# Conditioned transformer layer with mixed token branches and routed expert blocks

A Trainium2 kernel in raw Bass, and a series of changes to it. Each change is traced through the code, then its result is given.

Five engine programs run side by side and are ordered only by counting semaphores. A first part computes the modulation, the projections, the mixing branches and the router tables; a second part loops over expert blocks 0 to `last_b`. For each block Pool gathers rows of `h2_d` into `xg`, the tensor engine transposes them through banks 6 and 7, `up` accumulates in banks 0 to 3, and the vector and scalar engines apply the gated activation. `down` then accumulates in banks 4 and 5, `evac_y` scales that result into the single buffer `y_sb`, and Pool scatters `y_sb` to `ys_d`. Progress is counted by semaphores such as `w2_used` (four per `down`), `b_yev` (one per `evac_y`) and `b_sca` (sixteen per scatter).

## The inputs

The reference program's inputs, by name, type and shape:

~~~text
x: float32 [1, 512, 1024]
c: float32 [1, 1024]
w_mod: float32 [1, 1024, 6144]
b_mod: float32 [1, 6144]
norm1_g: float32 [1, 1024]
w_in: float32 [1, 1024, 2048]
conv_w: float32 [1, 31, 256]
conv_b: float32 [1, 256]
conv_norm_g: float32 [1, 256]
conv_norm_b: float32 [1, 256]
rel_bias: float32 [32, 4]
pool_w: float32 [1, 4, 64, 64]
pool_scale: float32 [1, 256]
sgu_norm_g: float32 [1, 256]
sgu_norm_b: float32 [1, 256]
sgu_w: float32 [1, 4, 128, 128]
sgu_b: float32 [1, 4, 128]
mix_out_g: float32 [1, 1024]
w_out: float32 [1, 1024, 1024]
norm2_g: float32 [1, 1024]
router_w: float32 [1, 1024, 32]
router_b: float32 [1, 32]
exp_w1: float32 [1, 32, 1024, 2048]
exp_b1: float32 [1, 32, 2048]
exp_w2: float32 [1, 32, 1024, 1024]
exp_b2: float32 [1, 32, 1024]
final_norm_g: float32 [1024]
~~~

## The kernel

This version passes the check below. Parts that the changes do not touch are left out, as marked.

~~~python
import math
from contextlib import ExitStack
import numpy as np
import concourse.bass as bass
from concourse import mybir
ALU = mybir.AluOpType
ACT = mybir.ActivationFunctionType
AX = mybir.AxisListType
F32 = mybir.dt.float32
BF16 = mybir.dt.bfloat16
U32 = mybir.dt.uint32
P = 128
D, S = 1024, 512
NT = S // P
KC = D // P
GW, NH, HD = 256, 4, 64
TAPS = 31
PADT = TAPS - 1
NE, TOPK, DFF = 32, 4, 1024
LIM, ALPHA, EPS = 7.0, 1.702, 1e-6
MAXBLK = NE + S * TOPK // P
EMPTY = 4096
NBUCK, MAXDIST = 32, 128
NDIST = S + P
NEG = -1.0e30
C_ID, C_TRI, C_STRICT, C_ONES, C_SLOT = 0, 128, 256, 384, 512
C_PM = 640
C_IOB = 641
C_IOE = C_IOB + MAXBLK
C_TOK = C_IOE + NE
C_ASG = C_TOK + NT
C_RW = C_ASG + NT * TOPK
C_RC = C_RW + 2
C_EPS = C_RC + 32
C_N = C_EPS + 1
# ... lines 36 to 56 left out
def distance_buckets():
    dist = (S - 1) - np.arange(NDIST)
    n = np.maximum(dist, 0)
    exact = NBUCK // 2
    large = exact + (np.log(np.maximum(n, 1).astype(np.float32) / np.float32(exact)) / np.float32(math.log(MAXDIST / exact))
                     * (NBUCK - exact)).astype(np.int32)
    b = np.where(n < exact, n, np.minimum(large, NBUCK - 1))
    out = np.zeros((NBUCK + 1, NDIST), np.float32)
    out[:NBUCK] = (b[None, :] == np.arange(NBUCK)[:, None]) & (dist >= 0)[None, :]
    out[NBUCK:] = np.where(dist < 0, NEG, 0.0)
    return out
def build(nc, a, consts_d, buckets_d, out_d):
    with ExitStack() as ctx:
        def sb(name, shape, dt=F32):
            return ctx.enter_context(nc.sbuf_tensor(name, shape, dt))
        def sem(name):
            return ctx.enter_context(nc.semaphore(name))
# ... lines 74 to 94 left out
        def view(kb, n):
            return arena[:, kb * 256:kb * 256 + n]
# ... lines 97 to 119 left out
        aT = view(34, D).rearrange("p (c s) -> p c s", c=KC)
        xT = view(38, D).rearrange("p (c s) -> p c s", c=KC)
        xg = view(42, D)
        y_sb = view(46, D)
        hot = view(50, NT * P).rearrange("p (t s) -> p t s", t=NT)
        selA = view(52, P // 2).bitcast(BF16)
        selB = arena[:, 52 * 256 + P // 2:52 * 256 + P].bitcast(BF16)
        routing = view(60, 1024)
        fin_g = rows[:, 0, :]
        lg = routing[:, 0:NT * NE].rearrange("p (t e) -> p t e", t=NT)
        memb = routing[:, 128:256].rearrange("p (t e) -> p t e", t=NT)
        pos = routing[:, 256:384].rearrange("p (t e) -> p t e", t=NT)
        eqk = routing[:, 384:512].rearrange("p (t e) -> p t e", t=NT)
        tmpk = routing[:, 512:640].rearrange("p (t e) -> p t e", t=NT)
        v8 = routing[:, 640:672].rearrange("p (t k) -> p t k", t=NT)
        i8 = routing[:, 672:704].bitcast(U32).rearrange("p (t k) -> p t k", t=NT)
        i8f = routing[:, 704:736].rearrange("p (t k) -> p t k", t=NT)
        gk = routing[:, 736:752].rearrange("p (t k) -> p t k", t=NT)
        gsum = routing[:, 752:756]
        cnt = routing[:, 768:800]
        nblk = routing[:, 800:832]
        bend = routing[:, 832:864]
        bstart = routing[:, 864:896]
        slot_no = routing[:, 896:1024]
        vtab = view(53, NT * NE * 4).rearrange("p (t e c) -> p t e c", t=NT, c=4)
        egf = sb("egf", [P, MAXBLK])
        egi = sb("egi", [P, MAXBLK], U32)
        bendi = sb("bendi", [P, NE + 1], U32)
        idx_out = sb("idx_out", [P, MAXBLK], U32)
        idx_tok = sb("idx_tok", [P, MAXBLK], U32)
        gcol = sb("gcol", [P, MAXBLK])
        cur_out = sb("cur_out", [P, 1], U32)
        cur_tok = sb("cur_tok", [P, 1], U32)
        cmp_be = view(0, MAXBLK * NE).rearrange("p (b e) -> p b e", b=MAXBLK)
        ps = ctx.enter_context(nc.psum_tensor("ps", [P, 8, 512], F32))
        bias_d = nc.dram_tensor("bias_scratch", [NH, NDIST], F32).ap()
        skew_d = nc.dram_tensor("skew_scratch", [NH, P, NDIST], F32).ap()
        h2_d = nc.dram_tensor("h2_scratch", [S, D], F32).ap()
        ys_d = nc.dram_tensor("ys_scratch", [S * TOPK, D], F32).ap()
        ident = cst[:, C_ID:C_ID + P]
        ones = cst[:, C_ONES:C_ONES + P]
        eps = cst[:, C_EPS:C_EPS + 1]
        def col(r):
            return pc[:, r:r + 1]
        l_cst, l_par, l_x, l_row, l_sgu = (sem("l_" + n) for n in ("cst", "par", "x", "row", "sgu"))
        l_w1 = [sem(f"l_w1_{k}") for k in range(KC)]
        l_w2 = [sem(f"l_w2_{c}") for c in range(4)]
        l_bt, l_x1, l_be, l_pw = (sem("l_" + n) for n in ("bt", "x1", "be", "pw"))
        l_fin = [sem(f"l_fin_{t}") for t in range(NT)]
        st_bias, st_h2, st_out = (sem("st_" + n) for n in ("bias", "h2", "out"))
        names = """e_act e_glu m_modA t_par c_par c_cond v_ss a_ss v_var a_sd v_xn t_bias c_bias v_mod0 m_mod0 c_mod t_hT a_hT
                   p_proj e_proj w1_free a_scaled g_added g_acc m_mod c_mod12 t_wmix c_wmix g_pw v_conv t_conv
                   v_convE v_poolT m_pool v_sgu m_sgu v_sguE s_att v_att a_att t_att a_attT o_att v_attO
                   v_cx a_silu v_mixed t_mixT a_mixT m_out v_x1 v_h2 t_h2T a_h2T m_lg v_gexp a_gexp v_memb m_rank
                   v_tables g_bf v_chain v_conv_in""".split()
        s = {n: sem(n) for n in names}
        (b_hot, b_tab, b_idx, b_gat, b_xps, b_xT, b_min, b_sig, b_hread, b_act, b_aps, b_aT, b_yev, b_sca,
         b_selA, b_selB, b_chain, b_cur, b_curs, b_lin, b_issued) = (sem("b_" + n) for n in (
             "hot", "tab", "idx", "gat", "xps", "xT", "min", "sig", "hread", "act", "aps", "aT", "yev",
             "sca", "selA", "selB", "chain", "cur", "curs", "lin", "issued"))
        w1_used, w2_used = sem("w1_used"), sem("w2_used")
        f_sum, f_sq, f_sd, f_o = sem("f_sum"), sem("f_sq"), sem("f_sd"), sem("f_o")
        x_rows = a["x"].rearrange("b (t p) d -> p (b t) d", p=P)
        wmod_r = a["w_mod"].rearrange("l (k p) (g n) -> (l k) p g n", p=P, g=6)
        win_r = a["w_in"].rearrange("l (k p) n -> (l k) p n", p=P)
        wout_r = a["w_out"].rearrange("l (c j p) n -> (l c) p j n", p=P, j=2)
        w1_r = a["exp_w1"].rearrange("l e (k p) n -> (l e) k p n", p=P)
        w2_r = a["exp_w2"].rearrange("l e (c p j) n -> (l e) c p (j n)", p=P, j=2)
        ys_r = ys_d.rearrange("(t p k) d -> t p (k d)", p=P, k=TOPK)
        out_r = out_d.rearrange("b (t p) d -> (b t) p d", p=P)
        N_PAR = 12
        def part(t):
            return slice(P * t, P * (t + 1))
        PROJ = [("g", 0, 2), ("a", 0, 0), ("g", 1, 3), ("a", 1, 1), ("f", 4, 4), ("f", 5, 5), ("f", 6, 6), ("f", 7, 7)]
        PROJ += [("v", t, None) for t in range(NT)]
        PROJ += [("f", 8, 10), ("f", 9, 11)]
        PROJ += [("s", t, None) for t in range(NT)]
        NPROJ = len(PROJ)
        ATT = [(h, q) for q in range(NT) for h in range(NH)]
        NA = len(ATT)
        def settle(eng):
            eng.wait_ge(s["v_tables"], 1)
        block = ctx.enter_context(nc.Block())
        @block.sync
        def _(sp):
            sp.dma_start(cst[:], consts_d).then_inc(l_cst, 16)
            for r, name in ((R_C, "c"), (R_N1, "norm1_g"), (R_N2, "norm2_g"), (R_MIX, "mix_out_g"), (R_CB, "conv_b")):
                n = a[name].shape[1] // P
                sp.dma_start(parms[r:r + n, :], a[name].rearrange("l (r q) -> (l r) q", q=P)).then_inc(l_par, 16)
            sp.dma_start(parms[R_BMOD:R_BMOD + 48, :], a["b_mod"].rearrange("l (r q) -> (l r) q", q=P)).then_inc(l_par, 16)
            sp.dma_start(taps_r[:], a["conv_w"].rearrange("l t (h q) -> (l t h) q", q=P)).then_inc(l_par, 16)
            sp.dma_start(sgub_r[:], a["sgu_b"].rearrange("l h q -> (l h) q")).then_inc(l_par, 16)
            sp.dma_start(relb[0:NBUCK, :], a["rel_bias"]).then_inc(l_par, 16)
            sp.dma_start(relb[NBUCK:NBUCK + 1, :], consts_d[0:1, C_ONES:C_ONES + NH]).then_inc(l_par, 16)
            sp.dma_start(buckets, buckets_d).then_inc(l_par, 16)
            sp.dma_start(sguw_r, a["sgu_w"].rearrange("l h i j -> i (l h) j")).then_inc(l_par, 16)
            for k in range(KC):
                sp.dma_start(w1_slots[:, k, :].rearrange("p (g n) -> p g n", g=2), wmod_r[k][:, 0:2, :]).then_inc(l_w1[k], 16)
                if k == 1:
                    sp.dma_start(x_sb, x_rows).then_inc(l_x, 16)
            for k in range(KC):
                sp.wait_ge(s["v_mod0"], k + 1)
                sp.dma_start(w1_slots[:, k, :], win_r[k]).then_inc(l_w1[k], 16)
            for i in range(2 * KC):
                if i >= 4:
                    sp.wait_ge(s["g_added"], i - 3)
                dst = w2_slots[:, i % 4, :].rearrange("p (g n) -> p g n", g=2)
                if i < KC:
                    sp.dma_start(dst, wmod_r[i][:, 3:5, :]).then_inc(l_w2[i % 4], 16)
                else:
                    sp.dma_start(dst[:, 0, :], wmod_r[i - KC][:, 2, :]).then_inc(l_w2[i % 4], 16)
                    sp.dma_start(dst[:, 1, :], wmod_r[i - KC][:, 5, :]).then_inc(l_w2[i % 4], 16)
            for c in range(4):
                sp.wait_ge(s["g_added"], 2 * KC - 3 + c)
                sp.dma_start(w2_slots[:, c, :].rearrange("p (j n) -> p j n", j=2), wout_r[c]).then_inc(l_w2[c], 16)
            for k in range(KC):
                sp.wait_ge(s["p_proj"], NPROJ)
# ... lines 237 to 244 left out
            def load_w1(e, ge):
                for k in range(KC):
                    sp.wait_ge(w1_used, ge * KC + (k + 1))
                    settle(sp)
                    sp.wait_ge(l_w1[k], 16 * (e + 2))
                    settle(sp)
                    sp.dma_start(w1_slots[:, k, :], w1_r[e, k]).then_inc(l_w1[k], 16)
            def load_w2(e, ge):
                for c in range(4):
                    sp.wait_ge(w2_used, ge * 4 + (c + 1))
                    settle(sp)
                    sp.wait_ge(l_w2[c], 16 * (e + 7))
                    settle(sp)
                    sp.dma_start(w2_slots[:, c, :], w2_r[e, c]).then_inc(l_w2[c], 16)
            ge0 = sp.value_load(bendi[0:1, 0:1], min_val=0, max_val=MAXBLK - 1)
# ... lines 260 to 274 left out
            for t in range(NT):
                sp.wait_ge(f_o, t + 1)
                sp.dma_start(out_r[t], x1[:, t, :]).then_inc(st_out, 16)
            sp.wait_ge(st_out, 16 * NT)
        @block.gpsimd
        def _(pool):
            for i, name in enumerate(("conv_norm_g", "conv_norm_b", "pool_scale", "sgu_norm_g", "sgu_norm_b")):
                pool.dma_start(lrows[:, i, :], a[name].to_broadcast([P, GW])).then_inc(l_row, 16)
            pool.dma_start(rb_sb[:], a["router_b"].to_broadcast([P, NE])).then_inc(l_row, 16)
            pool.dma_start(rw_sb[:], a["router_w"].rearrange("l (k p) e -> p (l k) e", p=P)).then_inc(l_row, 16)
            pool.wait_ge(s["c_bias"], 1)
            pool.dma_start(bias_d, bias_row).then_inc(st_bias, 16)
            pool.wait_ge(s["v_xn"], NT)
            pool.wait_ge(st_bias, 16)
            for h in range(NH):
                pool.dma_start(skew_d[h], bias_d[h:h + 1, :].to_broadcast([P, NDIST])).then_inc(st_bias, 16)
            pool.wait_ge(st_bias, 80)
            pool.dma_start(bias_t, bass.AP(tensor=skew_d.tensor, offset=P - 1,
                                           ap=[[NDIST - 1, P], [P * NDIST, NH], [1, S]])).then_inc(l_bt, 16)
            pool.wait_ge(s["m_mod0"], 1)
            nc.gpsimd.memset(poolw, 0.0).then_inc(s["g_pw"], 1)
            pool.wait_ge(s["g_pw"], 1)
            for g in range(4):
                q = slice(64 * (g % 2), 64 * (g % 2) + 64)
                pool.dma_start(poolw[q, g // 2, q], a["pool_w"][0, g]).then_inc(l_pw, 16)
            for i in range(2 * KC):
                pool.wait_ge(s["a_scaled"], i + 1)
                if i == KC:
                    pool.wait_ge(s["m_modA"], 1)
                if i % KC == 0:
                    nc.gpsimd.tensor_copy(acc12, w2_slots[:, i % 4, :]).then_inc(s["g_added"], 1)
                else:
                    pool.wait_ge(s["g_added"], i)
                    nc.gpsimd.tensor_tensor(acc12, acc12, w2_slots[:, i % 4, :], ALU.add).then_inc(s["g_added"], 1)
            pool.wait_ge(s["v_attO"], NA)
            pool.wait_ge(s["v_sguE"], 8)
            pool.dma_start(x1, x_rows).then_inc(l_x1, 16)
            pool.dma_start(gate1, a["b_mod"][:, 2 * D:3 * D].to_broadcast([P, D])).then_inc(l_x1, 16)
            pool.dma_start(g2row, a["b_mod"][:, 5 * D:6 * D].to_broadcast([P, D])).then_inc(l_x1, 16)
            for j in range(3):
                pool.dma_start(b_f32[32 * j:32 * j + 32, 0:2048], a["exp_b1"][0]).then_inc(l_be, 16)
                pool.dma_start(b_f32[32 * j:32 * j + 32, 2048:3072], a["exp_b2"][0]).then_inc(l_be, 16)
            pool.wait_ge(l_be, 96)
            nc.gpsimd.tensor_copy(b_bf, b_f32[0:96, :]).then_inc(s["g_bf"], 1)
            pool.wait_ge(s["g_bf"], 1)
            nc.gpsimd.tensor_tensor(b_f32[0:96, :], b_f32[0:96, :], b_bf, ALU.subtract).then_inc(s["g_bf"], 1)
            pool.wait_ge(s["g_bf"], 2)
            nc.gpsimd.tensor_copy(b_bf[32:64, :], b_f32[32:64, :]).then_inc(s["g_bf"], 1)
            nc.gpsimd.tensor_copy(b_bf[64:96, :], b_f32[64:96, :]).then_inc(s["g_bf"], 1)
            pool.wait_ge(s["g_bf"], 4)
            nc.gpsimd.tensor_tensor(b_f32[64:96, :], b_f32[64:96, :], b_bf[64:96, :], ALU.subtract).then_inc(s["g_bf"], 1)
            pool.wait_ge(s["g_bf"], 5)
            nc.gpsimd.tensor_copy(b_bf[64:96, :], b_f32[64:96, :]).then_inc(s["g_bf"], 1)
            def gather(g):
                pool.wait_ge(b_idx, g + 1)
                nc.gpsimd.tensor_copy(cur_tok[:], idx_tok[:, bass.ds(g, 1)]).then_inc(b_cur, 1)
                pool.wait_ge(b_cur, g + 1)
                pool.sem_inc(b_issued, 1)
                pool.indirect_dma_start(xg, None, h2_d, bass.IndirectOffsetOnAxis(ap=cur_tok[:], axis=0)).then_inc(b_gat, 16)
            def scatter(g):
                pool.wait_ge(b_yev, g + 2)
                nc.gpsimd.tensor_copy(cur_out[:], idx_out[:, bass.ds(g, 1)]).then_inc(b_curs, 1)
                pool.wait_ge(b_curs, g + 1)
                pool.sem_inc(b_issued, 1)
                pool.indirect_dma_start(ys_d, bass.IndirectOffsetOnAxis(ap=cur_out[:], axis=0), y_sb, None,
                                        bounds_check=S * TOPK - 1, oob_is_err=False).then_inc(b_sca, 16)
            pool.wait_ge(st_h2, 16 * NT)
            pool.wait_ge(s["t_h2T"], KC)
            pool.dma_start(fin_g, a["final_norm_g"].rearrange("(l d) -> l d", l=1).to_broadcast([P, D])).then_inc(l_x1, 16)
            pool.wait_ge(s["v_tables"], 1)
            last_b = pool.value_load(bendi[0:1, NE:NE + 1], min_val=0, max_val=MAXBLK - 2)
            gather(0)
            pool.wait_ge(b_xps, 1)
            gather(1)
            with pool.Fori(1, last_b + 1) as g:
                pool.wait_ge(b_xps, g + 1)
                pool.wait_ge(b_gat, g * 16 + 16)
                gather(g + 1)
                scatter(g - 1)
                pool.wait_ge(b_sca, g * 16)
            scatter(last_b)
        @block.scalar
        def _(act):
            act.wait_ge(l_cst, 16)
            act.wait_ge(s["c_par"], 1)
            nc.scalar.activation(cond[:], pc[:, R_C:R_C + KC], ACT.Silu).then_inc(s["c_cond"], 1)
            act.wait_ge(l_x, 16)
            for t in range(NT):
                nc.scalar.activation(rows[:, t, :], x_sb[:, t, :], ACT.Square, accum_out=st[:, t:t + 1]).then_inc(s["a_ss"], 1)
            sq = [0]
            def root(dst, src, n):
                sq[0] += 1
                act.wait_ge(s["v_var"], sq[0])
                nc.scalar.activation(dst, src, ACT.Sqrt, bias=eps, scale=1.0 / n).then_inc(s["a_sd"], 1)
            def own_root(dst, src, n, sums):
                act.wait_ge(s["a_ss"], sums)
                nc.scalar.activation(dst, src, ACT.Sqrt, bias=eps, scale=1.0 / n).then_inc(s["a_sd"], 1)
            own_root(st[:, 4:8], st[:, 0:4], D, NT)
            act.wait_ge(s["c_mod"], 1)
            for k in range(KC):
                act.wait_ge(s["t_hT"], k + 1)
                nc.scalar.activation(colsT[:, k, :], ps[:, k % 2, :], ACT.Identity, bias=mod[:, k:k + 1],
                                     scale=gs1[:, k:k + 1]).then_inc(s["a_hT"], 1)
            for i, (kind, n, _) in enumerate(PROJ):
                bank = ps[:, 2 + i % 4, :]
                if kind != "a":
                    act.wait_ge(s["p_proj"], i + 1)
                if kind == "g":
                    nc.scalar.activation(pT[:, 2 + n, :], bank, ACT.Sigmoid).then_inc(s["e_act"], 1)
                elif kind == "f":
                    nc.scalar.activation(pT[:, n, :], bank, ACT.Copy).then_inc(s["e_act"], 1)
                elif kind == "v":
                    act.wait_ge(st_bias, 16)
                    nc.scalar.activation(pR[:, n, 0:GW], bank[:, 0:GW], ACT.Copy).then_inc(s["e_act"], 1)
                elif kind == "s":
                    nc.scalar.activation(pR[:, n, GW:3 * GW], bank, ACT.Gelu).then_inc(s["e_act"], 1)
                if i >= 2:
                    c = i - 2
                    act.wait_ge(l_w2[c % 4], 16 * (c // 4 + 1) if c < KC else 32 * (c // 4))
                    nc.scalar.activation(w2_slots[:, c % 4, :], w2_slots[:, c % 4, :], ACT.Copy,
                                         scale=cond[:, c % KC:c % KC + 1]).then_inc(s["a_scaled"], 1)
            root(st[:, 32:48], st[:, 16:32], HD)
            root(st[:, 52:56], st[:, 48:52], GW)
            act.wait_ge(s["v_cx"], 1)
            nc.scalar.activation(rows[:, :, 0:GW], rows[:, :, 0:GW], ACT.Silu).then_inc(s["a_silu"], 1)
            def att_exp(i):
                h, q = ATT[i]
                n = P * (q + 1)
                act.wait_ge(s["v_att"], i + 1)
                nc.scalar.activation(prob[:, i % 2, 0:n], prob[:, i % 2, 0:n], ACT.Exp, bias=st[:, 64 + i:65 + i],
                                     accum_out=st[:, 80 + i:81 + i]).then_inc(s["a_att"], 1)
            def att_evac(i):
                n = P * (ATT[i][1] + 1)
                act.wait_ge(s["t_att"], i + 1)
                if i >= 2:
                    act.wait_ge(s["o_att"], i - 1)
                nc.scalar.activation(probT[:, i % 2, 0:n], ps[:, i % 2, 0:n], ACT.Copy).then_inc(s["a_attT"], 1)
            for i in range(NA + 1):
# ... lines 413 to 441 left out
            def evac_xT(g):
                act.wait_ge(b_xps, g + 1)
                for k in range(KC):
                    last = nc.scalar.activation(xT[:, k, :], ps[:, 6 + k // 4, P * (k % 4):P * (k % 4) + P], ACT.Identity,
                                                bias=mod[:, 24 + k:25 + k], scale=gs2[:, k:k + 1])
                last.then_inc(b_xT, 1)
            def evac_aT(g):
                act.wait_ge(b_aps, g + 1)
                for j in range(2):
                    last = nc.scalar.activation(aT[:, 4 * j:4 * j + 4, :], ps[:, 6 + j, :].rearrange("p (c q) -> p c q", c=4), ACT.Copy)
                last.then_inc(b_aT, 1)
            def sigmoid(g):
                for j in range(2):
                    act.wait_ge(b_min, g * 2 + (j + 1))
                    sl = slice(512 * j, 512 * j + 512)
                    nc.scalar.activation(a_s[:, sl], a_g[:, sl], ACT.Sigmoid, scale=ALPHA).then_inc(b_sig, 1)
            def evac_y(g, wait_scatter):
                act.wait_ge(w2_used, g * 4 + 8)
                if wait_scatter:
                    act.wait_ge(b_sca, g * 16)
                nc.scalar.activation(y_sb.rearrange("p (j n) -> p j n", j=2), ps[:, 4:6, :], ACT.Copy,
                                     scale=gcol[:, bass.ds(g, 1)]).then_inc(b_yev, 1)
            evac_xT(0)
            sigmoid(0)
# ... lines 466 to 483 left out
        def _(dve):
            V = nc.vector
            chain = [0]
            def link(ins):
                chain[0] += 1
                ins.then_inc(s["v_chain"], 1)
                dve.wait_ge(s["v_chain"], chain[0])
            dve.wait_ge(s["t_par"], 3)
            link(V.tensor_copy(pc[:], ps[:, 0, 0:R_N + 2 * TAPS]))
# ... lines 493 to 532 left out
            A, B = pT[:, 2, :], pT[:, 3, :]
            def double(dst, src, lag, half):
                q = slice(64, P) if half else slice(0, P)
                V.tensor_copy(dst[q, 0:lag], src[q, 0:lag]).then_inc(s["v_chain"], 1)
                chain[0] += 1
                link(V.tensor_tensor(dst[q, lag:S], src[q, lag:S], src[q, 0:S - lag], ALU.add))
            def pooled(c, lo, hi):
                for q, src in ((slice(0, 64), lo), (slice(64, P), hi)):
                    z = pT[q, 8 + c, :]
                    link(V.tensor_tensor(src[q, 0:16], src[q, 0:16], cst[q, C_RC + 16 * c:C_RC + 16 * c + 16], ALU.mult))
                    link(V.tensor_tensor(z[:, 0:16], src[q, 0:16], z[:, 0:16], ALU.subtract))
                    link(V.scalar_tensor_tensor(z[:, 16:S], src[q, 16:S], cst[q, C_RW + c:C_RW + c + 1], z[:, 16:S],
                                                ALU.mult, ALU.subtract))
# ... lines 546 to 557 left out
            def centre(dst, src, n, base, g):
                m = st[:, base:base + g]
                link(V.tensor_reduce(m, src, AX.X, ALU.add))
                link(V.tensor_scalar(m, m, -1.0 / n, None, ALU.mult))
                link(V.tensor_tensor(dst, src, m[:, :, None].to_broadcast([P, g, n]), ALU.add))
# ... lines 563 to 589 left out
            def att_scores(i):
                h, q = ATT[i]
                n = P * (q + 1)
                dve.wait_ge(s["s_att"], i + 1)
                if i >= 2:
                    dve.wait_ge(s["t_att"], i - 1)
                link(V.scalar_tensor_tensor(prob[:, i % 2, 0:n], ps[:, 6 + h % 2, 0:n], HD ** -0.5,
                                            bias_t[:, h, S - P - P * q:S], ALU.mult, ALU.add))
                V.tensor_reduce(st[:, 64 + i:65 + i], prob[:, i % 2, 0:n], AX.X, ALU.max, negate=True).then_inc(s["v_att"], 1)
            def att_norm(i):
                h, q = ATT[i]
                dve.wait_ge(s["o_att"], i + 1)
                link(V.reciprocal(st[:, 80 + i:81 + i], st[:, 80 + i:81 + i]))
                V.tensor_scalar(rows[:, q, GW + HD * h:GW + HD * h + HD], ps[:, 2 + i % 2, 0:HD], st[:, 80 + i:81 + i],
                                None, ALU.mult).then_inc(s["v_attO"], 1)
# ... lines 605 to 693 left out
            def one_hot(g):
                e = dve.value_load(egi[0:1, bass.ds(g, 1)], min_val=0, max_val=NE - 1)
                dve.wait_ge(b_tab, g)
                for t in range(NT):
                    last = V.tensor_scalar(hot[:, t, :], slot_no, pos[:, t, bass.ds(e, 1)], None, ALU.is_equal)
                last.then_inc(b_hot, 1)
                dve.wait_ge(b_hot, g + 1)
                V.tensor_scalar(slot_no, slot_no, float(P), None, ALU.add).then_inc(b_chain, 1)
                dve.wait_ge(b_chain, g + 1)
            def table(g):
                dve.wait_ge(b_tab, g + 1)
                V.tensor_scalar(idx_out[:, bass.ds(g, 1)], ps[:, 6, 0:1], float(EMPTY), None, ALU.add)
                V.tensor_copy(idx_tok[:, bass.ds(g, 1)], ps[:, 6, 1:2])
                V.tensor_copy(gcol[:, bass.ds(g, 1)], ps[:, 6, 2:3]).then_inc(b_idx, 1)
            def select(dst, g, signal):
                V.tensor_tensor(dst[0:96, :], cst[0:96, C_PM:C_PM + 1].to_broadcast([96, P]),
                                egf[0:96, bass.ds(g, 1)].to_broadcast([96, P]), ALU.is_equal).then_inc(signal, 1)
            def swiglu(g, first=False):
# ... lines 712 to 721 left out
                for j in range(2):
                    sl = slice(512 * j, 512 * j + 512)
                    V.scalar_tensor_tensor(a_l[:, sl], a_l[:, sl], 1.0, a_g[:, sl], ALU.add, ALU.mult).then_inc(b_lin, 1)
                for j in range(2):
                    sl = slice(512 * j, 512 * j + 512)
                    dve.wait_ge(b_sig, g * 2 + (j + 1))
                    dve.wait_ge(b_lin, g * 2 + (j + 1))
                    V.tensor_tensor(a_l[:, sl], a_l[:, sl], a_s[:, sl], ALU.mult).then_inc(b_act, 1)
            one_hot(0)
            table(0)
            select(selA, 0, b_selA)
            one_hot(1)
            table(1)
            swiglu(0, first=True)
            dve.wait_ge(w1_used, 2 * KC)
            select(selA, 1, b_selA)
            select(selB, 0, b_selB)
            with dve.Fori(1, last_b + 1) as g:
                one_hot(g + 1)
                table(g + 1)
                swiglu(g)
                dve.wait_ge(w1_used, g * KC + 2 * KC)
                select(selA, g + 1, b_selA)
                dve.wait_ge(w2_used, g * 4 + 4)
                select(selB, g, b_selB)
            for t in range(NT):
                dve.wait_ge(l_fin[t], 16)
# ... lines 749 to 759 left out
        def _(pe):
            T = nc.tensor
            def turn(bank, k, src, ev, done):
                for t in range(NT):
                    last = T.transpose(ps[:, bank, part(t)], src[:, t, P * k:P * k + P], ident)
                last.then_inc(done, 1)
# ... lines 766 to 775 left out
            def column_sums(bank, acc, done):
                for j in range(16):
                    last = T.matmul(ps[:, bank, j:j + 1], acc[:, P * j:P * j + P], ones[:, 0:1], start=True, stop=True)
                last.then_inc(done, 1)
# ... lines 780 to 833 left out
            def att_scores(i):
                h, q = ATT[i]
                hp = slice(HD * (h % 2), HD * (h % 2) + HD)
                if i == 0:
                    pe.wait_ge(s["v_sgu"], 1)
                if i >= 2:
                    pe.wait_ge(s["v_att"], i - 1)
                T.matmul(ps[:, 6 + h % 2, 0:P * (q + 1)], pT[hp, 4 + h // 2, part(q)], pT[hp, 6 + h // 2, 0:P * (q + 1)],
                         start=True, stop=True).then_inc(s["s_att"], 1)
            def att_turn(i):
                h, q = ATT[i]
                pe.wait_ge(s["a_att"], i + 1)
                if i == 0:
                    pe.wait_ge(s["c_mod12"], 1)
                if i >= 2:
                    pe.wait_ge(s["a_attT"], i - 1)
                for j in range(q + 1):
                    last = T.transpose(ps[:, i % 2, part(j)], prob[:, i % 2, part(j)], ident)
                last.then_inc(s["t_att"], 1)
            def att_out(i):
                h, q = ATT[i]
                pe.wait_ge(s["a_attT"], i + 1)
                if i >= 2:
                    pe.wait_ge(s["v_attO"], i - 1)
                for j in range(q + 1):
                    last = T.matmul(ps[:, 2 + i % 2, 0:HD], probT[:, i % 2, part(j)], pR[:, j, HD * h:HD * h + HD],
                                    start=(j == 0), stop=(j == q))
                last.then_inc(s["o_att"], 1)
# ... lines 862 to 867 left out
                        for h in range(NH):
                            last = T.matmul(ps[:, 4 + t // 2, GW * (t % 2) + HD * h:GW * (t % 2) + HD * h + HD], wmixT[:, h, :],
                                            pR[:, t, 2 * GW + HD * h:2 * GW + HD * h + HD], start=True, stop=True)
                    last.then_inc(s["m_sgu"], 1)
                if 1 <= i <= NA:
                    att_turn(i - 1)
                if i >= 2:
                    att_out(i - 2)
            pe.wait_ge(s["g_added"], 2 * KC)
            pe.wait_ge(s["v_sguE"], 8)
            pe.wait_ge(s["v_att"], NA)
            for j in range(4):
                last = T.matmul(ps[:, 4 + j, :], ones, acc12[:, 512 * j:512 * j + 512], start=True, stop=True)
            last.then_inc(s["m_mod"], 1)
            pe.wait_ge(s["v_mixed"], NT)
            for k in range(KC):
                if k >= 2:
                    pe.wait_ge(s["a_mixT"], k - 1)
                turn(k % 2, k, rows, None, s["t_mixT"])
            pe.wait_ge(s["a_mixT"], KC)
            pe.wait_ge(s["c_mod12"], 3)
            pe.wait_ge(s["v_attO"], NA)
            for c in range(4):
                pe.wait_ge(l_w2[c], 112)
            for t in range(NT):
                if t >= 2:
                    pe.wait_ge(s["v_x1"], t - 1)
                for n in range(2):
                    for k in range(KC):
                        last = T.matmul(ps[:, 2 + 2 * (t % 2) + n, :], colsT[:, k, part(t)],
                                        w2_slots[:, k // 2, 1024 * (k % 2) + 512 * n:1024 * (k % 2) + 512 * n + 512],
                                        start=(k == 0), stop=(k == KC - 1))
                    last.then_inc(s["m_out"], 1)
            pe.wait_ge(s["v_h2"], NT)
            for k in range(KC):
                if k >= 2:
                    pe.wait_ge(s["a_h2T"], k - 1)
                turn(k % 2, k, rows, None, s["t_h2T"])
            pe.wait_ge(s["a_h2T"], KC)
            pe.wait_ge(l_row, 16 * 7)
            pe.wait_ge(s["v_x1"], NT)
            for t in range(NT):
                for k in range(KC):
                    last = T.matmul(ps[:, 2, NE * t:NE * t + NE], colsT[:, k, part(t)], rw_sb[:, k, :],
                                    start=(k == 0), stop=(k == KC - 1))
            last.then_inc(s["m_lg"], 1)
            pe.wait_ge(s["v_memb"], 1)
            strict = cst[:, C_STRICT:C_STRICT + P]
            for t in range(NT):
                for j in range(t + 1):
                    T.matmul(ps[:, 3, NE * t:NE * t + NE], strict if j == t else ones, memb[:, j, :],
                             start=(j == 0), stop=(j == t))
            for t in range(NT):
                last = T.matmul(ps[:, 3, 128:128 + NE], ones, memb[:, t, :], start=(t == 0), stop=(t == NT - 1))
            last.then_inc(s["m_rank"], 1)
            pe.nop().then_inc(w1_used, KC)
            pe.nop().then_inc(w2_used, 4)
            pe.nop().then_inc(b_yev, 1)
            pe.wait_ge(s["v_tables"], 1)
            last_b = pe.value_load(bendi[0:1, NE:NE + 1], min_val=0, max_val=MAXBLK - 2)
            def expert(g):
                return pe.value_load(egi[0:1, bass.ds(g, 1)], min_val=0, max_val=NE - 1)
            def table(g):
                e = expert(g)
                pe.wait_ge(b_hot, g + 1)
                pe.wait_ge(b_xT, g)
                for t in range(NT):
                    last = T.matmul(ps[:, 6, 0:4], hot[:, t, :], vtab[:, t, bass.ds(e, 1), :].rearrange("p e c -> p (e c)"),
                                    start=(t == 0), stop=(t == NT - 1))
                last.then_inc(b_tab, 1)
            def turn_rows(g, first=False):
                pe.wait_ge(b_gat, g * 16 + 16)
                pe.wait_ge(b_idx, g + 1)
                if not first:
                    pe.wait_ge(b_aT, g - 1)
                for k in range(KC):
                    last = T.transpose(ps[:, 6 + k // 4, part(k % 4)], xg[:, P * k:P * k + P], ident)
                last.then_inc(b_xps, 1)
            def turn_act(g):
                pe.wait_ge(b_act, g * 2 + 2)
                for i in range(KC):
                    last = T.transpose(ps[:, 6 + i // 4, part(i % 4)],
                                       a_l.rearrange("p (c q j) -> p c j q", c=4, j=2)[:, i // 2, i % 2, :], ident)
                last.then_inc(b_aps, 1)
            def up(g, e, first=False):
                pe.wait_ge(b_selA, g + 1)
                pe.wait_ge(b_xT, g + 1)
                if not first:
                    pe.wait_ge(b_hread, g)
                for n in range(4):
                    T.matmul(ps[:, n, :], selA[0:96, :], b_bf[:, 512 * n:512 * n + 512], start=True, stop=False)
                for k in range(KC):
                    pe.wait_ge(l_w1[k], e * 16 + 48)
                    for n in range(4):
                        last = T.matmul(ps[:, n, :], xT[:, k, :], w1_slots[:, k, 512 * n:512 * n + 512],
                                        start=False, stop=(k == KC - 1))
                    last.then_inc(w1_used, 1)
                    if k == 1:
                        table(g + 1)
                    if k == 4 and not first:
                        pe.wait_ge(b_idx, g + 2)
                        turn_act(g - 1)
            def down(g, e, first=False):
                pe.wait_ge(b_selB, g + 1)
                pe.wait_ge(b_aT, g + 1)
                if not first:
                    pe.wait_ge(b_yev, g + 1)
                for n in range(2):
                    T.matmul(ps[:, 4 + n, :], selB[0:96, :], b_bf[:, 2048 + 512 * n:2560 + 512 * n], start=True, stop=False)
                for c in range(4):
                    pe.wait_ge(l_w2[c], e * 16 + 128)
                    for j in range(2):
                        for n in range(2):
                            last = T.matmul(ps[:, 4 + n, :], aT[:, 2 * c + j, :],
                                            w2_slots[:, c, 1024 * j + 512 * n:1024 * j + 512 * n + 512],
                                            start=False, stop=(c == 3 and j == 1))
                    last.then_inc(w2_used, 1)
            pe.wait_ge(s["g_bf"], 6)
            table(0)
            turn_rows(0, first=True)
            up(0, expert(0), first=True)
            turn_rows(1, first=True)
            with pe.Fori(1, last_b + 1) as g:
                up(g, expert(g))
                turn_rows(g + 1)
                down(g - 1, expert(g - 1))
            pe.wait_ge(b_xT, last_b + 2)
            turn_act(last_b)
            down(last_b, expert(last_b))
_OUTS = [((1, S, D), "float32")]
_INS = ["x", "c", "w_mod", "b_mod", "norm1_g", "w_in", "conv_w", "conv_b", "conv_norm_g", "conv_norm_b", "rel_bias", "pool_w",
        "pool_scale", "sgu_norm_g", "sgu_norm_b", "sgu_w", "sgu_b", "mix_out_g", "w_out", "norm2_g", "router_w", "router_b",
        "exp_w1", "exp_b1", "exp_w2", "exp_b2", "final_norm_g"]
def kernel(**inputs):
    import concourse.bacc as bacc
    from concourse.bass_utils import run_bass_kernel_spmd
    nc = bacc.Bacc("TRN2", target_bir_lowering=False, num_devices=1)
    arrays, args = {}, {}
    for name in _INS:
        v = np.ascontiguousarray(inputs[name])
        arrays[f"in_{name}"] = v
        args[name] = nc.dram_tensor(f"in_{name}", v.shape, mybir.dt.from_np(v.dtype), kind="ExternalInput").ap()
    extra = []
    for name, v in (("consts", constants()), ("buckets", distance_buckets())):
        arrays[f"in_{name}"] = v
        extra.append(nc.dram_tensor(f"in_{name}", v.shape, F32, kind="ExternalInput").ap())
    out = nc.dram_tensor("out_0", _OUTS[0][0], F32, kind="ExternalOutput").ap()
    build(nc, args, extra[0], extra[1], out)
    r = run_bass_kernel_spmd(nc, [arrays], core_ids=[0])
    return r.results[0]["out_0"]
~~~

## The check

Each version is built for the chip and then run in the instruction-level simulator with its race detector on. The run must end, and the outputs must be finite and agree with the reference within bounds. A version can fail by a data race (a PSUM bank conflict among them), a semaphore race, a deadlock, NaN or inf, wrong values, a read of memory that it has not written, or a refusal by the build. The simulator fills memory that was never written with NaN and refuses most reads of bytes that still belong to an earlier tile.

## Change 1, to the kernel above

~~~diff
--- before.py
+++ after.py
@@ -332,7 +332,7 @@
                 pool.sem_inc(b_issued, 1)
                 pool.indirect_dma_start(xg, None, h2_d, bass.IndirectOffsetOnAxis(ap=cur_tok[:], axis=0)).then_inc(b_gat, 16)
             def scatter(g):
-                pool.wait_ge(b_yev, g + 2)
+                pool.wait_ge(b_yev, g + 1)
                 nc.gpsimd.tensor_copy(cur_out[:], idx_out[:, bass.ds(g, 1)]).then_inc(b_curs, 1)
                 pool.wait_ge(b_curs, g + 1)
                 pool.sem_inc(b_issued, 1)
@@ -922,7 +922,6 @@
             last.then_inc(s["m_rank"], 1)
             pe.nop().then_inc(w1_used, KC)
             pe.nop().then_inc(w2_used, 4)
-            pe.nop().then_inc(b_yev, 1)
             pe.wait_ge(s["v_tables"], 1)
             last_b = pe.value_load(bendi[0:1, NE:NE + 1], min_val=0, max_val=MAXBLK - 2)
             def expert(g):
@@ -971,7 +970,7 @@
                 pe.wait_ge(b_selB, g + 1)
                 pe.wait_ge(b_aT, g + 1)
                 if not first:
-                    pe.wait_ge(b_yev, g + 1)
+                    pe.wait_ge(b_yev, g)
                 for n in range(2):
                     T.matmul(ps[:, 4 + n, :], selB[0:96, :], b_bf[:, 2048 + 512 * n:2560 + 512 * n], start=True, stop=False)
                 for c in range(4):
~~~

The change removes the `pe.nop()` that raised `b_yev` once in advance and lowers the `b_yev` thresholds in `scatter` and `down` by one. Two things are to be checked: whether `scatter(g)` reads `y_sb` only after `evac_y` has written block `g`, and whether `down(g)` overwrites `ps[:, 4:6, :]` only after `evac_y` has read block `g - 1`.

`evac_y(g)` writes `y_sb` in one activation, whose completion raises `b_yev` by 1; after the diff no other printed line raises it. The Trainium skill ("PSUM — Partial Sum Buffer") states that ScalarE's queue is strict FIFO, so `b_yev` at `g + 1` means that `evac_y(0)` to `evac_y(g)` have finished. `scatter(g)` waits for exactly `g + 1` on Pool before its DMA reads `y_sb`, so block `g` is in the buffer.

`down(g)` starts with `start=True` matmuls into banks 4 and 5, the banks that `evac_y(g - 1)` reads as `ps[:, 4:6, :]`. Its wait for `g` covers `evac_y(0)` to `evac_y(g - 1)`, so that read is over. `down(0)` has no earlier block to wait for, and its threshold is 0.

The waits do not close a circle. `evac_y(g)` needs `w2_used` at `4 * g + 8`, which is 4 from the `pe.nop()` plus 4 from each of `down(0)` to `down(g)`. With `wait_scatter` set it also needs `scatter(g - 1)`, whose `b_yev` threshold is `g`. On `b_yev`, `down(g)` waits for nothing later than `evac_y(g - 1)`. `scatter(last_b)` needs `last_b + 1`, one increment for each block.

Verdict: it passes the check.

Result: the version passed the check.

## Change 2, on top of change 1

~~~diff
--- before.py
+++ after.py
@@ -970,7 +970,7 @@
                 pe.wait_ge(b_selB, g + 1)
                 pe.wait_ge(b_aT, g + 1)
                 if not first:
-                    pe.wait_ge(b_yev, g)
+                    pe.wait_ge(b_yev, g + 1)
                 for n in range(2):
                     T.matmul(ps[:, 4 + n, :], selB[0:96, :], b_bf[:, 2048 + 512 * n:2560 + 512 * n], start=True, stop=False)
                 for c in range(4):
~~~

The change raises the `b_yev` threshold in `down` from `g` to `g + 1`, leaving the wait in `scatter` at `g + 1` and no advance increment. Two things are to be checked: whether `scatter(g)` sends `y_sb` only once block `g` is in it, and whether `b_yev` can reach `g + 1` without the `w2_used` increments that `down(g)` itself makes.

In the version it starts from, `b_yev` begins at 0 and its one printed increment is the `.then_inc(b_yev, 1)` in `evac_y`. `scatter(g)` waits for `g + 1`, which only the completions of `evac_y(0)` to `evac_y(g)` supply. Its DMA would therefore read `y_sb` with block `g` in it, and this place is in order.

`down(g)` now waits for `g + 1` as well, so it asks for `evac_y(g)`, the evacuation of its own result. `evac_y(g)` waits for `w2_used` at `g * 4 + 8`. The `pe.nop()` supplies 4 and each `down` supplies 4, so that sum needs all of `down(0)` to `down(g)`.

The circle closes at block 0. The loop's call `down(g - 1, expert(g - 1))` at `g` = 1 leaves `first` at `False`, and PE stops in `down(0)` with `b_yev` at 0 against 1. ACT stops in `evac_y(0)` with `w2_used` at 4 against 8. The missing 4 belong to matmuls that PE would issue after its wait, so neither engine moves. Pool's `scatter(0)` waits for the same first `b_yev` increment, and the kernel never ends.

Verdict: it deadlocks.

Result: the version deadlocked.

~~~text
DeadlockException: Deadlock detected!
simulate(): machine quiescent with 10 timeline(s) still parked — deadlock:
  Core 0: ACT waits for PE, PE waits for ACT.
  The program has branches, so an instruction said to be still to come may never run.
  Core 0: ACT is stuck at I-986 (Activation, kernel.py:462): w2_used (Sem213) is 4 and must be >= 8. PE I-2941 (Matmult, kernel.py:980) would add 1, but comes 6 instructions after I-2931, where PE is stuck; 7 more instructions would add to it.
  Core 0: PE is stuck at I-2931 (Matmult, kernel.py:975): b_yev (Sem203) is 0 and must be >= 1. ACT I-986 (Activation, kernel.py:462) would add 1, but ACT is stuck at it; 2 more instructions would add to it.
[cut]
~~~

## Change 3, to the kernel above

~~~diff
--- before.py
+++ after.py
@@ -922,7 +922,6 @@
             last.then_inc(s["m_rank"], 1)
             pe.nop().then_inc(w1_used, KC)
             pe.nop().then_inc(w2_used, 4)
-            pe.nop().then_inc(b_yev, 1)
             pe.wait_ge(s["v_tables"], 1)
             last_b = pe.value_load(bendi[0:1, NE:NE + 1], min_val=0, max_val=MAXBLK - 2)
             def expert(g):
~~~

The change removes the `pe.nop()` that raised `b_yev` by one before the blocks and leaves every wait on that semaphore as it was. Two things are to be checked: whether the increments from `evac_y` alone let `down(g)` pass its wait for `g + 1`, and whether they let `scatter(g)` pass its wait for `g + 2`, including at `last_b`.

`down` takes `first=False` by default, and both printed calls, `down(g - 1, expert(g - 1))` and `down(last_b, expert(last_b))`, leave it so. `down(0)` therefore executes `pe.wait_ge(b_yev, g + 1)` with a threshold of 1. With the `pe.nop()` gone, `b_yev` is 0 and `evac_y`, first for block 0, is the one printed source of an increment. `evac_y(0)` waits for `w2_used` at 8, of which 4 came in advance; the four increments of `down(0)` sit on matmuls behind its wait. PE needs `evac_y(0)`, and ACT needs `down(0)`: the circle is closed with `b_yev` at 0 and `w2_used` at 4.

`scatter(g)` waits for `g + 2`, which is now `g + 2` evacuations. `scatter(last_b)` would want `last_b + 2`. The total of `w2_used` is 4 plus 4 for each of `last_b + 1` blocks, or `4 * last_b + 8`, which admits `evac_y(last_b)` and no later one. That is a second fault. It is not the one that decides, since `scatter(0)` already waits for 2 while the first increment never comes.

Verdict: it deadlocks.

Result: the version deadlocked.

~~~text
DeadlockException: Deadlock detected!
simulate(): machine quiescent with 10 timeline(s) still parked — deadlock:
  Core 0: ACT waits for PE, PE waits for ACT.
  The program has branches, so an instruction said to be still to come may never run.
  Core 0: ACT is stuck at I-988 (Activation, kernel.py:462): w2_used (Sem213) is 4 and must be >= 8. PE I-2943 (Matmult, kernel.py:980) would add 1, but comes 6 instructions after I-2933, where PE is stuck; 7 more instructions would add to it.
  Core 0: PE is stuck at I-2933 (Matmult, kernel.py:975): b_yev (Sem203) is 0 and must be >= 1. ACT I-988 (Activation, kernel.py:462) would add 1, but ACT is stuck at it; 2 more instructions would add to it.
[cut]
~~~
